# A change to a kernel

A Trainium2 kernel in Tile. Each change is traced through the code before it is run; then its result is given, and at the end why.

## The inputs

From the reference program:

~~~python
D_MODEL = 1024
BATCH = 1
SEQ = 512
DEPTH = 2
MLA_HEADS = 4
MLA_Q_LORA = 384
MLA_KV_LORA = 256
MLA_NOPE_DIM = 128
MLA_ROPE_DIM = 64
MLA_V_DIM = 128
MLA_WIDTH = MLA_HEADS * MLA_V_DIM
ROPE_THETA = 10000.0
Q_BLOCK = 128
MLSTM_HEADS = 4
MLSTM_HEAD_DIM = 64
MLSTM_WIDTH = MLSTM_HEADS * MLSTM_HEAD_DIM
MLSTM_CONV = 5
MLSTM_CHUNK = 64
FNET_GROUPS = 4
FNET_GROUP_DIM = 64
FNET_WIDTH = FNET_GROUPS * FNET_GROUP_DIM
MIX_WIDTH = MLA_WIDTH + MLSTM_WIDTH + FNET_WIDTH
IN_SPLITS = (MLA_Q_LORA, MLA_KV_LORA, MLA_ROPE_DIM, MLSTM_WIDTH, MLSTM_WIDTH, MLSTM_WIDTH, 4 * MLSTM_HEADS, FNET_WIDTH)
D_IN = MLA_Q_LORA + MLA_KV_LORA + MLA_ROPE_DIM + 3 * MLSTM_WIDTH + 4 * MLSTM_HEADS + FNET_WIDTH
D_FF = 2816
PLE_DIM = 256
EPS = 1e-6
kernel_name = 'hybrid_mla_mlstm_fnet_macaron_encoder'
~~~

The reference program's inputs, by name, type and shape:

~~~text
x: float32 [1, 512, 1024]
p: float32 [2, 1, 512, 256]
positions: int32 [1, 512]
ffn1_norm: float32 [2, 1024]
ffn1_w_gate: float32 [2, 1024, 2816]
ffn1_w_up: float32 [2, 1024, 2816]
ffn1_w_down: float32 [2, 2816, 1024]
mix_norm: float32 [2, 1024]
w_in: float32 [2, 1024, 1744]
mla_q_norm: float32 [2, 384]
mla_w_uq: float32 [2, 384, 768]
mla_kv_norm: float32 [2, 256]
mla_w_ukv: float32 [2, 256, 1024]
mlstm_conv_w: float32 [2, 5, 256]
mlstm_conv_b: float32 [2, 256]
mlstm_w_q: float32 [2, 4, 64, 64]
mlstm_w_k: float32 [2, 4, 64, 64]
mlstm_i_bias: float32 [2, 2, 4]
mlstm_f_bias: float32 [2, 2, 4]
mlstm_head_norm: float32 [2, 256]
mlstm_skip: float32 [2, 256]
fnet_w: float32 [2, 4, 64, 64]
fnet_b: float32 [2, 256]
w_out: float32 [2, 1024, 1024]
ffn2_norm: float32 [2, 1024]
ffn2_w_gate: float32 [2, 1024, 2816]
ffn2_w_up: float32 [2, 1024, 2816]
ffn2_w_down: float32 [2, 2816, 1024]
ple_gate_norm: float32 [2, 1024]
ple_w_gate: float32 [2, 1024, 1024]
ple_w_proj: float32 [2, 256, 1024]
ple_post_norm: float32 [2, 1024]
final_norm: float32 [1024]
~~~

## The kernel

This version passes the check below. Parts that the changes do not touch are left out, as marked.

~~~python
import math
from contextlib import ExitStack
import numpy as np
import concourse.bass as bass
import concourse.tile as tile
from concourse import mybir
from concourse._compat import with_exitstack
F32 = mybir.dt.float32
F32R = mybir.dt.float32r
I32 = mybir.dt.int32
AF = mybir.ActivationFunctionType
ALU = mybir.AluOpType
AX = mybir.AxisListType
P = 128
L = 2
D = 1024
T = 512
NT = T // P
NK = D // P
DFF = 2816
NF = DFF // P
QL = 384
KVL = 256
NH = 4
PLE = 256
EPS = 1e-6
HALF = T // 2
NB = HALF + 2
CHUNK = 8 * P
MLA_SCALE = (128 + 64) ** -0.5
_G = {}
# ... lines 32 to 36 left out
GW = _off
NG = L * GW + 8
C_ID = 0
C_ID2 = C_ID + P
C_DFT = C_ID2 + 64
C_INV = C_DFT + 2 * P
C_SGN = C_INV + 1
C_N = C_SGN + 1
TWO_PI = 2.0 * math.pi
# ... lines 46 to 48 left out
CH = {}
_n = 0
def _chunks(name, count):
    global _n
    CH[name] = _n
    _n += count
# ... lines 55 to 68 left out
NCH = _n
@with_exitstack
def trunk(ctx: ExitStack, tc, xT, pT, pos, W, gains, cst, dftc, out):
    nc = tc.nc
    pools = lambda name, bufs, **kw: ctx.enter_context(tc.tile_pool(name=name, bufs=bufs, **kw))
# ... lines 74 to 76 left out
    wp = pools("wp", 3)
    sp = pools("sp", 2)
    ps = pools("ps", 4, space=bass.MemoryType.PSUM)
    def bank(tag="ps"):
        return ps.tile([P, T], F32, tag=tag, name=tag)
    mm = nc.tensor.matmul
    V, S, G = nc.vector, nc.scalar, nc.gpsimd
    gv = cp.tile([P, NG], F32, name="gv")
    nc.scalar.dma_start(gv, gains)
    cs = cp.tile([P, C_N], F32, name="cs")
    ident = cs[:, C_ID:C_ID + P]
    ones = cp.tile([P, 1], F32, name="ones")
    V.memset(ones, 1.0)
    identr = cp.tile([P, P], F32R, name="identr")
    ident2 = cp.tile([P, 64], F32R, name="ident2")
    mask = cp.tile([P, 2 * P], F32R, name="mask")
    def late_constants():
        S.copy(identr, ident)
        S.copy(ident2, cs[:, C_ID2:C_ID2 + 64])
        m = sp.tile([P, T], F32, tag="sq", name="m", bufs=1)[:, 0:2 * P]
        V.memset(m, 0.0)
        for d in range(2):
            b = m[:, d * P:(d + 1) * P]
            sgn = 1 if d == 0 else -1
            G.affine_select(b, b, pattern=[[sgn, P]], compare_op=ALU.is_ge, fill=-1e30, base=0, channel_multiplier=-sgn)
        S.copy(mask, m)
    def gcol(l, name, i=0):
        o, _ = _G[name]
        c = l * GW + o + i
        return gv[:, c:c + 1]
    def lo_of(lo, x, hi):
        V.tensor_tensor(lo, x, hi.bitcast(F32), op=ALU.subtract)
    def split(hi, lo, x):
        S.copy(hi, x)
        lo_of(lo, x, hi)
    ahead = {}
    def stream(l, c, width=CHUNK):
        if (l, c) in ahead:
            return ahead.pop((l, c))
        raw = wp.tile([P, width], F32, tag="wraw", name="wraw", bufs=3)
        nc.sync.dma_start(raw, W[l, c, :, 0:width])
        hi = wp.tile([P, width], F32R, tag="whi", name="whi")
        lo = wp.tile([P, width], F32R, tag="wlo", name="wlo")
        split(hi, lo, raw)
        return hi, lo
    def mm3(o, wh, wl, xh, xl, first, last):
        mm(o, wh, xh, start=first, stop=False)
        mm(o, wh, xl, start=False, stop=False)
        mm(o, wl, xh, start=False, stop=last)
    def rsqrt(y, v, n):
        s = sp.tile([P, n], I32, tag="rs_i", name="rs_i")
        V.tensor_single_scalar(s, v.bitcast(I32), 1, op=ALU.arith_shift_right)
        g = sp.tile([P, n], I32, tag="rs_g", name="rs_g")
        V.tensor_scalar(g, s, -1.0, 1597463007.0, op0=ALU.mult, op1=ALU.add)
        g = g.bitcast(F32)
        for i in range(3):
            a = sp.tile([P, n], F32, tag="rs_a", name="rs_a")
            V.scalar_tensor_tensor(a, g, -0.5, g, op0=ALU.mult, op1=ALU.mult)
            V.tensor_tensor(a, a, v, op=ALU.mult)
            t = y if i == 2 else sp.tile([P, n], F32, tag="rs_y", name="rs_y")
            V.scalar_tensor_tensor(t, a, 1.5, g, op0=ALU.add, op1=ALU.mult)
            g = t
    class Norm:
        def __init__(self, n):
            self.n, self.acc = n, None
        def add(self, x):
            if self.acc is None:
                self.acc = sp.tile([P, T], F32, tag="sqacc", name="sqacc")
                S.activation(self.acc, x, AF.Square)
            else:
                sq = sp.tile([P, T], F32, tag="sq", name="sq", bufs=1)
                S.activation(sq, x, AF.Square)
                V.tensor_tensor(self.acc, self.acc, sq, op=ALU.add)
        def tok(self):
            pt = bank("pm")
            for c in range(NT):
                mm(pt[:, c:c + 1], self.acc[:, c * P:(c + 1) * P], ones, start=True, stop=True)
            var = sp.tile([P, NT], F32, tag="var", name="var")
            V.tensor_scalar(var, pt[:, 0:NT], 1.0 / self.n, EPS, op0=ALU.mult, op1=ALU.add)
            r = sp.tile([P, NT], F32, tag="rtok", name="rtok", bufs=4)
            rsqrt(r, var, NT)
            return r
        def bc(self, r, scale=1.0):
            pb = bank("pm")
            for c in range(NT):
                mm(pb[:, c * P:(c + 1) * P], r[:, c:c + 1].to_broadcast([P, P]), ident, start=True, stop=True)
            rb = sp.tile([P, T], F32, tag="rbc", name="rbc", bufs=3)
            S.activation(rb, pb, AF.Copy, scale=scale)
            return rb
    cosT = cp.tile([P, T], F32, name="cosT")
    sinT = cp.tile([P, T], F32, name="sinT")
    def rope_tables():
        def tile(tag, dt=F32, bufs=None):
            return sp.tile([P, T], dt, tag=tag, name="rope", bufs=bufs)
# ... lines 171 to 178 left out
        V.tensor_scalar(k, k, big, None, op0=ALU.add)
# ... lines 180 to 182 left out
        V.tensor_scalar(k1, k, big1, None, op0=ALU.add)
        V.tensor_scalar(k1, k1, -big1, None, op0=ALU.add)
        k0 = tile("sqacc")
        V.tensor_tensor(k0, k, k1, op=ALU.subtract)
        for m, cc in ((k1, _c1), (k0, _c1), (k1, _c2), (k0, _c2), (k, _c3)):
            V.scalar_tensor_tensor(r, m, -cc, r, op0=ALU.mult, op1=ALU.add)
        V.tensor_scalar(r, r, math.pi, -math.pi, op0=ALU.min, op1=ALU.max)
        sn = tile("sq", bufs=1)
        S.activation(sn, r, AF.Sin)
        S.activation(r, r, AF.Sin, scale=0.5)
        V.tensor_scalar(sinT, sn, cs[:, C_SGN:C_SGN + 1], None, op0=ALU.mult)
        V.tensor_tensor(r, r, r, op=ALU.mult)
        V.tensor_scalar(cosT, r, -2.0, 1.0, op0=ALU.mult, op1=ALU.add)
    h = hp.tile([P, NK, T], F32, name="h")
    class Stage:
        def __init__(self, g):
            self.g, self.norm = g, Norm(D)
            self.hi, self.lo = [None] * NK, [None] * NK
        def chunk(self, m, norm=True):
            xh = xp.tile([P, T], F32R, tag="xh", name="xh", bufs=NK)
            S.activation(xh, h[:, m], AF.Copy, scale=self.g(m))
            xl = xp.tile([P, T], F32R, tag="xl", name="xl", bufs=NK)
            V.scalar_tensor_tensor(xl, h[:, m], self.g(m), xh.bitcast(F32), op0=ALU.mult, op1=ALU.subtract)
            self.hi[m], self.lo[m] = xh, xl
            if norm:
                self.norm.add(h[:, m])
        def finish(self):
            self.rt = self.norm.tok()
            self.rb = self.norm.bc(self.rt)
    def blocks(o, hi, lo, st, base=0):
        for k in range(NK):
            b = slice((base + k) * P, (base + k + 1) * P)
            mm3(o, hi[:, b], lo[:, b], st.hi[k], st.lo[k], k == 0, k == NK - 1)
    def ffn(l, cgu, cd, st, nxt, first=False):
        with tc.tile_pool(name="ap", bufs=2) as ap:
            acts, todo = [], []
            def gated(pg, pu):
                t = ap.tile([P, T], F32, tag="t", name="t")
                V.tensor_tensor(t, pg, st.rb, op=ALU.mult)
                S.activation(t, t, AF.Silu)
                a = ap.tile([P, T], F32, tag="a", name="a")
                V.tensor_tensor(a, pu, t, op=ALU.mult)
                ah = ap.tile([P, T], F32R, tag="ah", name="ah", bufs=NF)
                al = ap.tile([P, T], F32R, tag="al", name="al", bufs=NF)
                split(ah, al, a)
                acts.append((ah, al))
            for f in range(NF):
                ps2 = []
                for i in range(2):
                    wh, wl = stream(l, cgu + 2 * f + i)
                    ps2.append(bank("pm" if i else "ps"))
                    blocks(ps2[i], wh, wl, st)
                todo.append(ps2)
                if f == 1:
                    st.finish()
                if f >= 1:
                    for x in todo:
                        gated(*x)
                    todo = []
                if first and f == 3:
                    late_constants()
                    rope_tables()
            cur, at = None, -1
            for m in range(NK):
                py = bank("pm" if m % 2 else "ps")
                for f in range(NF):
                    b = m * NF + f
                    if b // 8 != at:
                        at = b // 8
                        cur = stream(l, cd + at)
                    c = slice((b % 8) * P, (b % 8 + 1) * P)
                    mm3(py, cur[0][:, c], cur[1][:, c], acts[f][0], acts[f][1], f == 0, f == NF - 1)
                y = ap.tile([P, T], F32, tag="t", name="t")
                V.tensor_tensor(y, py, st.rb, op=ALU.mult)
                V.scalar_tensor_tensor(h[:, m], y, 0.5, h[:, m], op0=ALU.mult, op1=ALU.add)
                nxt.chunk(m)
    def mix(l, st, nxt):
        with tc.tile_pool(name="mp", bufs=1) as mp:
            SLOTS = {"t2": 5, "tm": 3, "w1": 6, "sx": 4, "cx": 4, "m": 6, "hs": 2, "lat": 10}
            def t2(name, tag="t2", dt=F32):
                return mp.tile([P, T], dt, tag=tag, name=name, bufs=SLOTS[tag])
            def pair(name, tag):
                return t2(name + "h", tag, F32R), t2(name + "l", tag, F32R)
            def xpair():
                return (xp.tile([P, T], F32R, tag="xh", name="xh", bufs=NK),
                        xp.tile([P, T], F32R, tag="xl", name="xl", bufs=NK))
            def inT(i, tag="ps"):
                wh, wl = stream(l, CH["inT"] + i)
                pt = bank(tag)
                blocks(pt, wh, wl, st)
                return pt
            ys = [None] * NK
            def tokens(first, n, width):
                per = -(-NK // n)
                pns = [bank() for _ in range(NT)]
                for k in range(NK):
                    if k % per == 0:
                        wh, wl = stream(l, first + k // per, width * min(per, NK - k))
                    b = slice((k % per) * width, (k % per + 1) * width)
                    for c in range(NT):
                        ts = slice(c * P, (c + 1) * P)
                        xh, xl, pn = st.hi[k][:, ts], st.lo[k][:, ts], pns[c][:, 0:width]
                        mm(pn, xh, wh[:, b], start=k == 0, stop=False)
                        mm(pn, xh, wl[:, b], start=False, stop=False)
                        mm(pn, xl, wh[:, b], start=False, stop=k == NK - 1)
                return pns
            va = mp.tile([P, NT, NH, 65], F32, name="va")
            V.memset(va[:, :, :, 64:65], 1.0)
            g16 = mp.tile([P, NT, 16], F32, name="g16")
            o = l * GW + _G["ifb"][0]
            pns = tokens(CH["inN"], 3, 272)
            pmx = [inT(j, "pm") for j in range(2)]
            st.finish()
            for c in range(NT):
                V.scalar_tensor_tensor(g16[:, c], pns[c][:, 256:272], st.rt[:, c:c + 1], gv[:, o:o + 16],
                                       op0=ALU.mult, op1=ALU.add)
                S.activation(va[:, c, :, 0:64], pns[c][:, 0:256].rearrange("p (h d) -> p h d", d=64), AF.Copy,
                             scale=st.rt[:, c:c + 1])
            f8 = g16[:, :, 8:16]
            na = mp.tile([P, NT, 8], F32, name="na")
            V.scalar_tensor_tensor(na, f8, -1.0, f8, op0=ALU.mult, op1=ALU.min)
            S.activation(na, na, AF.Exp)
            S.activation(na, na, AF.Ln, bias=1.0)
            gp = mp.tile([P, NT, 2, 2, 32], F32, name="gp")
            V.memset(gp, 0.0)
            V.tensor_copy(gp[:, :, 0, :, 0:4], g16[:, :, 0:8].rearrange("p c (d h) -> p c d h", d=2))
            for d in range(2):
                V.scalar_tensor_tensor(gp[:, :, 1, d, 0:4], f8[:, :, 4 * d:4 * d + 4], 0.0, na[:, :, 4 * d:4 * d + 4],
                                       op0=ALU.min, op1=ALU.subtract)
            def row(name):
                return t2(name, "w1")[0:64]
            zrow = row("zrow")[:, 0:P]
            V.memset(zrow, 0.0)
            pq = bank("pm")
            for c in range(NT):
                nc.tensor.transpose(pq[:, c * P:(c + 1) * P], gp[:, c].rearrange("p q d h -> p (q d h)"), ident)
            iT, lfT = row("iT"), row("lfT")
            S.copy(iT, pq[0:64])
            V.tensor_copy(lfT, pq[64:128])
            mT, bT = row("mT"), row("bT")
            for d in range(2):
                q = slice(32 * d, 32 * d + 32)
                v = slice(None) if d == 0 else slice(None, None, -1)
                V.tensor_tensor_scan(mT[q, v], lfT[q, v], iT[q, v], 0.0, op0=ALU.add, op1=ALU.max)
                for c in range(NT):
                    bc, lc = bT[q, c * P:(c + 1) * P], lfT[q, c * P:(c + 1) * P]
                    V.tensor_tensor_scan(bc[:, v], zrow[q], lc[:, v], 0.0, op0=ALU.add, op1=ALU.add)
            mprev = mp.tile([64, NT], F32, name="mprev")
            V.memset(mprev, 0.0)
# ... lines 332 to 335 left out
            blm = mp.tile([64, NT], F32, name="blm")
            V.tensor_tensor(blm[0:32], b3[0:32, :, P - 1], m3[0:32, :, P - 1], op=ALU.subtract)
            V.tensor_tensor(blm[32:64], b3[32:64, :, 0], m3[32:64, :, 0], op=ALU.subtract)
            dec = mp.tile([64, NT], F32, name="dec")
            V.tensor_tensor(dec, blm, mprev, op=ALU.add)
            S.activation(dec, dec, AF.Exp)
            qhl = mp.tile([P, T], F32R, name="qhl")
            rhl = mp.tile([P, T], F32R, name="rhl")
            qa, qb = t2("qa"), t2("qb")
            V.tensor_tensor(iT, iT, bT, op=ALU.subtract)
            V.tensor_tensor(bT, bT, mT, op=ALU.subtract)
# ... lines 347 to 350 left out
            for q, z, w in ((qa, iT, blm), (qb[64:128], bT, mprev)):
                V.tensor_tensor(q[0:64].rearrange("p (c t) -> p c t", t=P), z.rearrange("p (c t) -> p c t", t=P),
                                w.unsqueeze(2).to_broadcast([64, NT, P]), op=ALU.add)
            cols = []
            for n, z in ((1, qa), (2, qb)):
                pq = bank("pm")
                w = 64 * n
                for c in range(NT):
                    nc.tensor.transpose(pq[:, c * w:(c + 1) * w], z[0:w, c * P:(c + 1) * P], ident[0:w, 0:w])
                src = pq[:, 0:NT * w].rearrange("p (c a d h) -> p c a d h", a=n, d=2, h=32)[:, :, :, :, 0:4]
                for a in range(n):
                    dst = mp.tile([P, NT, 2, 4], F32, name="col%d%d" % (n, a))
                    S.activation(dst, src[:, :, a], AF.Exp)
                    cols.append(dst)
            wsN, emN, wstN = cols
            pd = bank("pm")
            for j in range(4):
                for e in range(2):
                    r = 32 * (j // 2) + 2 * (j % 2) + e
                    mm(pd[64 * e:64 * e + 64, 4 * j:4 * j + 4], ident[0:64, r:r + 1].to_broadcast([64, 64]), dec,
                       start=True, stop=True)
            decN = mp.tile([P, 4, NT], F32, name="decN")
            V.tensor_copy(decN, pd[:, 0:16].rearrange("p (j c) -> p j c", c=NT))
            xc, xcs, sg = [], [], []
            for j in range(2):
                mx = t2("mx")
                V.tensor_tensor(mx, pmx[j], st.rb, op=ALU.mult)
                acc = t2("cacc")
                V.tensor_scalar(acc, mx, gcol(l, "cw", 2 * 2 + j), None, op0=ALU.mult)
                for i in (0, 1, 3, 4):
                    a, b = max(0, 2 - i), T - max(0, i - 2)
                    V.scalar_tensor_tensor(acc[:, a:b], mx[:, a + i - 2:b + i - 2], gcol(l, "cw", 2 * i + j), acc[:, a:b],
                                           op0=ALU.mult, op1=ALU.add)
                x1 = t2("xc", "sx")
                S.activation(x1, acc, AF.Silu, bias=gcol(l, "cb", j))
                hl = pair("xc", "cx")
                split(hl[0], hl[1], x1)
                V.tensor_scalar(x1, x1, gcol(l, "skip", j), None, op0=ALU.mult)
                xc.append(x1)
                xcs.append(hl)
            swh, swl = stream(l, CH["small"], 768)
            qT, kT, kN = [], [], []
            for j in range(2):
                for i, dst in ((0, qT), (1, kT)):
                    b = slice((2 * i + j) * P, (2 * i + j + 1) * P)
                    pt = bank("pm")
                    mm3(pt, swh[:, b], swl[:, b], xcs[j][0], xcs[j][1], True, True)
                    r = t2("qk", "m")
                    if i == 0:
                        S.activation(r, pt, AF.Copy, scale=0.125)
                    else:
                        S.copy(r, pt)
                    dst.append(r)
                b = slice((2 + j) * P, (3 + j) * P)
                pt = bank("pm")
                for c in range(NT):
                    ts = slice(c * P, (c + 1) * P)
                    mm3(pt[:, ts], xcs[j][0][:, ts], xcs[j][1][:, ts], swh[:, b], swl[:, b], True, True)
                r = t2("kN", "m")
                S.copy(r, pt)
                kN.append(r)
            Cst = [mp.tile([P, NT, 2, 65], F32, name="cst%d" % j) for j in range(2)]
            for d in range(2):
                order = (0, 1, 2) if d == 0 else (3, 2, 1)
                for j in range(2):
                    kw = t2("kw", "tm").rearrange("p (c h e) -> p c h e", c=NT, h=2)
                    V.tensor_tensor(kw, kN[j].rearrange("p (c h e) -> p c h e", c=NT, h=2),
                                    wsN[:, :, d, 2 * j:2 * j + 2].unsqueeze(3).to_broadcast([P, NT, 2, 64]), op=ALU.mult)
                    pu = bank("pm")
                    for i, c in enumerate(order):
                        for e in range(2):
                            mm(pu[64 * e:64 * e + 64, 65 * i:65 * i + 65], kw[:, c, e], va[:, c, 2 * j + e],
                               start=True, stop=True)
                    step = 1 if d == 0 else -1
                    for i, c in enumerate(order):
                        u = pu[:, 65 * i:65 * i + 65]
                        if i == 0:
                            V.tensor_copy(Cst[j][:, c + step, d], u)
                        else:
                            V.scalar_tensor_tensor(Cst[j][:, c + step, d], Cst[j][:, c, d],
                                                   decN[:, 2 * d + j, c:c + 1], u, op0=ALU.mult, op1=ALU.add)
            hs = [t2("hs", "hs") for _ in range(2)]
            for hd in range(NH):
                j, e = hd // 2, hd % 2
                er = slice(64 * e, 64 * e + 64)
                pS = bank("pm")
                for c in range(NT):
                    ts = slice(c * P, (c + 1) * P)
                    mm(pS[:, ts], kT[j][er, ts], qT[j][er, ts], start=True, stop=True)
                hN = mp.tile([P, 2, NT, 65], F32, tag="hN", name="hN", bufs=2)
                for d in range(2):
                    pr = bank("pm")
                    one = ident2[:, 32 * d + hd:32 * d + hd + 1].to_broadcast([P, P])
                    mm(pr, one, rhl, start=True, stop=False)
                    for c in range(NT):
                        ts = slice(c * P, (c + 1) * P)
                        mm(pr[:, ts], qhl[:, ts], one, start=False, stop=False)
                        mm(pr[:, ts], identr, mask[:, d * P:(d + 1) * P], start=False, stop=c == NT - 1)
                    E = t2("E", "tm")
                    S.activation(E, pr, AF.Exp)
                    V.tensor_tensor(E, E, pS, op=ALU.mult)
                    po = bank("pm")
                    for c in range(NT):
                        mm(po[:, 65 * c:65 * c + 65], E[:, c * P:(c + 1) * P], va[:, c, hd], start=True, stop=True)
                    cc = (1, 2, 3) if d == 0 else (0, 1, 2)
                    for c in cc:
                        mm(po[:, 260 + 65 * (c - cc[0]):260 + 65 * (c - cc[0]) + 65], qT[j][er, c * P:(c + 1) * P],
                           Cst[j][er, c, d], start=True, stop=True)
                    ti = t2("ti", "tm")[:, 0:195].rearrange("p (c v) -> p c v", v=65)
                    V.tensor_tensor(ti, po[:, 260:455].rearrange("p (c v) -> p c v", v=65),
                                    wstN[:, cc[0]:cc[0] + 3, d, hd].unsqueeze(2).to_broadcast([P, 3, 65]), op=ALU.mult)
                    pi3 = po[:, 0:260].rearrange("p (c v) -> p c v", v=65)
                    V.tensor_tensor(hN[:, d, cc[0]:cc[0] + 3], pi3[:, cc[0]:cc[0] + 3], ti, op=ALU.add)
                    lone = 0 if d == 0 else 3
                    S.copy(hN[:, d, lone], pi3[:, lone])
                den = sp.tile([P, 2, NT], F32, tag="den", name="den")
                V.scalar_tensor_tensor(den, hN[:, :, :, 64], -1.0, hN[:, :, :, 64], op0=ALU.mult, op1=ALU.max)
                V.tensor_tensor(den, den, emN[:, :, :, hd].rearrange("p c d -> p d c"), op=ALU.max)
                V.reciprocal(den, den)
                V.tensor_tensor(hN[:, :, :, 0:64], hN[:, :, :, 0:64], den.unsqueeze(3).to_broadcast([P, 2, NT, 64]),
                                op=ALU.mult)
                V.tensor_tensor(hs[j].rearrange("p (c e d) -> p c e d", c=NT, e=2)[:, :, e], hN[:, 0, :, 0:64],
                                hN[:, 1, :, 0:64], op=ALU.add)
            zs = [pair("z%d" % i, "lat") for i in range(2)]
            pns = tokens(CH["inF"], 2, 256)
            for c in range(NT):
                pn = pns[c]
                zh, zl = (z[:, (c % 2) * 256:(c % 2 + 1) * 256] for z in zs[c // 2])
                S.activation(zh, pn[:, 0:256], AF.Copy, scale=st.rt[:, c:c + 1])
                V.scalar_tensor_tensor(zl, pn[:, 0:256], st.rt[:, c:c + 1], zh.bitcast(F32),
                                       op0=ALU.mult, op1=ALU.subtract)
            dh, dl = [], []
            for i in range(2):
                raw = wp.tile([P, NT * NB], F32, tag="wraw", name="wraw", bufs=3)
                nc.sync.dma_start(raw, dftc[i])
                a = wp.tile([P, NT * NB], F32R, tag="whi", name="whi")
                b = wp.tile([P, NT * NB], F32R, tag="wlo", name="wlo")
                split(a, b, raw)
                dh.append(a)
                dl.append(b)
            fw = mp.tile([P, 2 * P], F32, name="fw")
            nc.sync.dma_start(fw, W[l, CH["small"], :, 512:768])
            pm = bank()
            for j in range(2):
                for i in range(2):
                    b = slice((2 * j + i) * P, (2 * j + i + 1) * P)
                    mm(pm[:, b], cs[:, C_DFT + i * P:C_DFT + (i + 1) * P], fw[:, j * P:(j + 1) * P], start=True, stop=True)
            mh, ml = pair("m", "lat")
            split(mh, ml, pm)
            for j in range(2):
                E2 = []
                for i in range(2):
                    mb = slice((2 * j + i) * P, (2 * j + i + 1) * P)
                    pu = bank()
                    for c in range(NT):
                        b = slice(c * NB, (c + 1) * NB)
                        zb = slice((c % 2) * 256 + j * P, (c % 2) * 256 + (j + 1) * P)
                        zh, zl = zs[c // 2]
                        mm3(pu[:, 0:NB], zh[:, zb], zl[:, zb], dh[i][:, b], dl[i][:, b], c == 0, c == NT - 1)
                    uh, ul = pair("u", "lat")
                    split(uh[:, 0:NB], ul[:, 0:NB], pu[:, 0:NB])
                    pe = bank()
                    mm3(pe[:, 0:NB], mh[:, mb], ml[:, mb], uh[:, 0:NB], ul[:, 0:NB], True, True)
                    E2.append(pe)
                os = t2("os")
                S.copy(os[:, 0:NB], E2[1][:, 0:NB])
                y = t2("yf")
                fb = gcol(l, "fb", j)
                V.scalar_tensor_tensor(y[:, 0:HALF + 1], E2[0][:, 0:HALF + 1], fb, os[:, 0:HALF + 1],
                                       op0=ALU.add, op1=ALU.subtract)
                V.scalar_tensor_tensor(y[:, T - 1:HALF:-1], E2[0][:, 1:HALF], fb, os[:, 1:HALF],
                                       op0=ALU.add, op1=ALU.add)
                ys[6 + j] = pair("y", "cx")
                split(*ys[6 + j], y)
            def latent(first, n, gname, width, scale=1.0):
                nm = Norm(width)
                fs, out = [], []
                for j in range(n):
                    pt = inT(first + j)
                    f = t2("lat")
                    V.tensor_tensor(f, pt, st.rb, op=ALU.mult)
                    nm.add(f)
                    fs.append(f)
                rb = nm.bc(nm.tok(), scale)
                for j, f in enumerate(fs):
                    V.scalar_tensor_tensor(f, f, gcol(l, gname, j), rb, op0=ALU.mult, op1=ALU.mult)
                    out.append(pair("lat", "lat"))
                    split(*out[j], f)
                return out
            def rope(src):
                rot = t2("rot")
                for q in range(4):
                    nc.scalar.dma_start(rot[32 * q:32 * q + 32], src[32 * (q ^ 1):32 * (q ^ 1) + 32])
                V.tensor_tensor(src, src, cosT, op=ALU.mult)
                V.tensor_tensor(rot, rot, sinT, op=ALU.mult)
                V.tensor_tensor(src, src, rot, op=ALU.add)
                hl = pair("rope", "w1")
                split(*hl, src)
                return hl
            ck = latent(4, 2, "kvn", KVL)
            pt = inT(6)
            kr = t2("kr")
            V.tensor_tensor(kr, pt, st.rb, op=ALU.mult)
            krh, krl = rope(kr)
            cq = latent(7, 3, "qn", QL, MLA_SCALE)
            for j in range(2):
                pt = inT(2 + j)
                s = t2("sg", "sx")
                V.tensor_tensor(s, pt, st.rb, op=ALU.mult)
                S.activation(s, s, AF.Sigmoid)
                sg.append(s)
            for j in range(2):
                h4 = hs[j].rearrange("p (g d) -> p g d", d=64)
                hv = t2("hv", "tm")
                S.activation(hv, hs[j], AF.Square)
                ssq = sp.tile([P, 2 * NT], F32, tag="ssq", name="ssq")
                V.tensor_reduce(ssq, hv.rearrange("p (g d) -> p g d", d=64), axis=AX.X, op=ALU.add)
                V.tensor_scalar(ssq, ssq, 1.0 / 64, EPS, op0=ALU.mult, op1=ALU.add)
                rr = sp.tile([P, 2 * NT], F32, tag="rr", name="rr")
                rsqrt(rr, ssq, 2 * NT)
                V.tensor_tensor(h4, h4, rr.unsqueeze(2).to_broadcast([P, 2 * NT, 64]), op=ALU.mult)
                pt = bank("pm")
                for c in range(NT):
                    nc.tensor.transpose(pt[:, c * P:(c + 1) * P], hs[j][:, c * P:(c + 1) * P], ident)
                y = t2("ym", "tm")
                V.scalar_tensor_tensor(y, pt, gcol(l, "hn", j), xc[j], op0=ALU.mult, op1=ALU.add)
                V.tensor_tensor(y, y, sg[j], op=ALU.mult)
                ys[4 + j] = pair("y", "sx")
                split(*ys[4 + j], y)
            def up(wh, wl, base, src):
                pt = bank()
                for j in range(len(src)):
                    b = slice((base + j) * P, (base + j + 1) * P)
                    mm3(pt, wh[:, b], wl[:, b], src[j][0], src[j][1], j == 0, j == len(src) - 1)
                return pt
            def ups(hd):
                wh, wl = stream(l, CH["ukq"] + hd, 640)
                k, q = xpair(), xpair()
                split(*k, up(wh, wl, 0, ck))
                split(*q, up(wh, wl, 2, cq))
                return k, q
            def rotary():
                wh, wl = stream(l, CH["uqr"], 768)
                for i in range(2):
                    f = t2("f")
                    S.copy(f, up(wh, wl, 3 * i, cq))
                    yield rope(f)
            def values():
                wh, wl = stream(l, CH["ukvv"])
                for c in range(NT):
                    pt = bank()
                    ts = slice(c * P, (c + 1) * P)
                    for j in range(2):
                        b = slice(j * T, (j + 1) * T)
                        mm3(pt, ck[j][0][:, ts], ck[j][1][:, ts], wh[:, b], wl[:, b], j == 0, j == 1)
                    v = xpair()
                    split(*v, pt)
                    yield v
            def scores(hd, k, q):
# ... lines 610 to 612 left out
                for c in range(NT):
# ... lines 614 to 620 left out
                    mx = sp.tile([P, 1], F32, tag="mxs", name="mxs", bufs=4)
                    V.tensor_reduce(mx, pS, axis=AX.X, op=ALU.max, negate=True)
                    pr = t2("prob", "m")
                    sm = sp.tile([P, 1], F32, tag="sms", name="sms", bufs=4)
                    S.activation(pr, pS, AF.Exp, bias=mx, accum_out=sm)
                    V.reciprocal(sm, sm)
                    dg = mp.tile([P, P], F32, tag="dg", name="dg", bufs=NT)
# ... lines 628 to 652 left out
            for m in range(NK):
                wh, wl = stream(l, CH["out"] + m)
                po = bank("pm" if m % 2 else "ps")
                ks = (6, 7, 4, 5, 0, 1, 2, 3)
                for i, k in enumerate(ks):
                    b = slice(k * P, (k + 1) * P)
                    mm3(po, wh[:, b], wl[:, b], ys[k][0], ys[k][1], i == 0, i == NK - 1)
                V.tensor_tensor(h[:, m], h[:, m], po, op=ALU.add)
                nxt.chunk(m)
    def ple(l, st, nxt):
        with tc.tile_pool(name="pp", bufs=2) as pp:
            raw = wp.tile([P, 2 * T], F32, tag="wraw", name="wraw", bufs=3)
            nc.sync.dma_start(raw, pT[l])
            ph = wp.tile([P, 2 * T], F32R, tag="whi", name="whi")
            pl = wp.tile([P, 2 * T], F32R, tag="wlo", name="wlo")
            split(ph, pl, raw)
            nm = Norm(D)
            es = []
            wj = None
            for m in range(NK):
                if m % 4 == 0:
                    wj = stream(l, CH["proj"] + m // 4)
                pe = bank("pm" if m % 2 else "ps")
                for j in range(2):
                    b = slice((2 * (m % 4) + j) * P, (2 * (m % 4) + j + 1) * P)
                    mm3(pe, wj[0][:, b], wj[1][:, b], ph[:, j * T:(j + 1) * T], pl[:, j * T:(j + 1) * T], j == 0, j == 1)
                e = pp.tile([P, T], F32, tag="e", name="e", bufs=NK)
                S.copy(e, pe)
                nm.add(e)
                es.append(e)
            st.finish()
            rb = nm.bc(nm.tok())
            for m in range(NK):
                V.scalar_tensor_tensor(es[m], es[m], gcol(l, "post", m), rb, op0=ALU.mult, op1=ALU.mult)
            for m in range(NK):
                gh, gl = stream(l, CH["gate"] + m)
                pg = bank("pm" if m % 2 else "ps")
                blocks(pg, gh, gl, st)
                t = pp.tile([P, T], F32, tag="t", name="t")
                V.tensor_tensor(t, pg, st.rb, op=ALU.mult)
                s = pp.tile([P, T], F32, tag="s", name="s")
                S.activation(s, t, AF.Sigmoid)
                V.tensor_tensor(s, s, es[m], op=ALU.mult)
                V.tensor_tensor(h[:, m], h[:, m], s, op=ALU.add)
                nxt(m)
    def stage(l, name):
        return Stage(lambda m: gcol(l, name, m))
    st = stage(0, "ffn1")
    for m in range(NK):
        nc.scalar.dma_start(h[:, m], xT[:, m])
        st.chunk(m, norm=False)
        if m in (0, 2, 4):
            c = CH["f1gu"] + m // 2
            ahead[0, c] = stream(0, c)
    nc.scalar.dma_start(cs, cst)
    for m in range(NK):
        st.norm.add(h[:, m])
    for l in range(L):
        s_mix, s_f2, s_pl = stage(l, "mix"), stage(l, "ffn2"), stage(l, "pleg")
        ffn(l, CH["f1gu"], CH["f1d"], st, s_mix, l == 0)
        mix(l, s_mix, s_f2)
        ffn(l, CH["f2gu"], CH["f2d"], s_f2, s_pl)
        if l + 1 < L:
            st = stage(l + 1, "ffn1")
            ple(l, s_pl, st.chunk)
        else:
            nm = Norm(D)
            ple(l, s_pl, lambda m: nm.add(h[:, m]))
            rb = nm.bc(nm.tok())
            for m in range(NK):
                V.scalar_tensor_tensor(h[:, m], h[:, m], gv[:, L * GW + m:L * GW + m + 1], rb, op0=ALU.mult, op1=ALU.mult)
                (nc.sync if m % 2 else nc.scalar).dma_start(out[:, m], h[:, m])
def _lhs(w):
    k, m = w.shape
    return w.reshape(k // P, P, m // P, P).transpose(2, 1, 0, 3).reshape(m // P, P, k)
def _rhs(w):
    k, n = w.shape
    return w.reshape(k // P, P, n).transpose(1, 0, 2).reshape(P, -1)
def _cols(v):
    return v.reshape(-1, P).T
def _pack(a):
    W = np.zeros((L, NCH, P, CHUNK), np.float32)
    gains = np.zeros((P, NG), np.float32)
    for l in range(L):
        def put(name, i, blk):
            W[l, CH[name] + i, :, :blk.shape[1]] = blk
# ... lines 739 to 748 left out
        cq, ckv, kr, mx, mv, mo, mif, fin = (w[:, o[i]:o[i + 1]] for i in range(8))
# ... lines 750 to 753 left out
        tiles = _lhs(np.concatenate([mx, mo, ckv, kr, kr, cq], 1))
        for i in range(10):
            put("inT", i, tiles[i])
# ... lines 757 to 794 left out
def _constants():
    cst = np.zeros((P, C_N), np.float64)
    cst[:, C_ID:C_ID + P] = np.eye(P)
    cst[:, C_ID2:C_ID2 + 64] = np.tile(np.eye(64), (2, 1))
# ... lines 799 to 811 left out
def kernel(**inputs):
# ... lines 813 to 826 left out
    args = [nc.dram_tensor(f"in_{n}", v.shape, mybir.dt.from_np(v.dtype), kind="ExternalInput").ap()
            for n, v in arrays.items()]
    args.append(nc.dram_tensor("out_0", (P, NK, T), F32, kind="ExternalOutput").ap())
# ... lines 830 to 835 left out
~~~

## The check

Each version is built for the chip and then run in the instruction-level simulator with its race detector on. The run must end, and the outputs must be finite and agree with the reference within bounds. A version can fail by a data race, a semaphore race, a deadlock, NaN or inf, wrong values, a read of memory that it has not written, or a refusal by the build. The simulator fills memory that was never written with NaN and refuses most reads of bytes that still belong to an earlier tile. Tile gives a tile its slot at its first write; tiles of one tag take their slots in the order in which the code first writes them, while other ready work may be reordered; a deadlock over slots is found when the kernel is built.

## Change 1, to the kernel above

~~~diff
--- before.py
+++ after.py
@@ -206,8 +206,9 @@
             self.hi[m], self.lo[m] = xh, xl
             if norm:
                 self.norm.add(h[:, m])
-        def finish(self):
+        def tok(self):
             self.rt = self.norm.tok()
+        def bc(self):
             self.rb = self.norm.bc(self.rt)
     def blocks(o, hi, lo, st, base=0):
         for k in range(NK):
@@ -216,6 +217,7 @@
     def ffn(l, cgu, cd, st, nxt, first=False):
         with tc.tile_pool(name="ap", bufs=2) as ap:
             acts, todo = [], []
+            ready = 2 if first else 0
             def gated(pg, pu):
                 t = ap.tile([P, T], F32, tag="t", name="t")
                 V.tensor_tensor(t, pg, st.rb, op=ALU.mult)
@@ -232,10 +234,12 @@
                     wh, wl = stream(l, cgu + 2 * f + i)
                     ps2.append(bank("pm" if i else "ps"))
                     blocks(ps2[i], wh, wl, st)
+                    if 2 * f + i == ready:
+                        st.tok()
+                    if 2 * f + i == ready + 1:
+                        st.bc()
                 todo.append(ps2)
-                if f == 1:
-                    st.finish()
-                if f >= 1:
+                if 2 * f + 1 > ready:
                     for x in todo:
                         gated(*x)
                     todo = []
@@ -272,7 +276,7 @@
                 blocks(pt, wh, wl, st)
                 return pt
             ys = [None] * NK
-            def tokens(first, n, width):
+            def tokens(first, n, width, after=()):
                 per = -(-NK // n)
                 pns = [bank() for _ in range(NT)]
                 for k in range(NK):
@@ -285,19 +289,21 @@
                         mm(pn, xh, wh[:, b], start=k == 0, stop=False)
                         mm(pn, xh, wl[:, b], start=False, stop=False)
                         mm(pn, xl, wh[:, b], start=False, stop=k == NK - 1)
+                    if k in after:
+                        after[k]()
                 return pns
             va = mp.tile([P, NT, NH, 65], F32, name="va")
             V.memset(va[:, :, :, 64:65], 1.0)
             g16 = mp.tile([P, NT, 16], F32, name="g16")
             o = l * GW + _G["ifb"][0]
-            pns = tokens(CH["inN"], 3, 272)
+            pns = tokens(CH["inN"], 3, 272, {3: st.tok, 6: st.bc})
             pmx = [inT(j, "pm") for j in range(2)]
-            st.finish()
             for c in range(NT):
                 V.scalar_tensor_tensor(g16[:, c], pns[c][:, 256:272], st.rt[:, c:c + 1], gv[:, o:o + 16],
                                        op0=ALU.mult, op1=ALU.add)
                 S.activation(va[:, c, :, 0:64], pns[c][:, 0:256].rearrange("p (h d) -> p h d", d=64), AF.Copy,
                              scale=st.rt[:, c:c + 1])
+            plat = [inT(4), inT(5)]
             f8 = g16[:, :, 8:16]
             na = mp.tile([P, NT, 8], F32, name="na")
             V.scalar_tensor_tensor(na, f8, -1.0, f8, op0=ALU.mult, op1=ALU.min)
@@ -318,7 +324,7 @@
                 nc.tensor.transpose(pq[:, c * P:(c + 1) * P], gp[:, c].rearrange("p q d h -> p (q d h)"), ident)
             iT, lfT = row("iT"), row("lfT")
             S.copy(iT, pq[0:64])
-            V.tensor_copy(lfT, pq[64:128])
+            S.copy(lfT, pq[64:128])
             mT, bT = row("mT"), row("bT")
             for d in range(2):
                 q = slice(32 * d, 32 * d + 32)
@@ -371,6 +377,7 @@
                        start=True, stop=True)
             decN = mp.tile([P, 4, NT], F32, name="decN")
             V.tensor_copy(decN, pd[:, 0:16].rearrange("p (j c) -> p j c", c=NT))
+            plat += [inT(6), inT(7)]
             xc, xcs, sg = [], [], []
             for j in range(2):
                 mx = t2("mx")
@@ -445,7 +452,7 @@
                     for c in range(NT):
                         ts = slice(c * P, (c + 1) * P)
                         mm(pr[:, ts], qhl[:, ts], one, start=False, stop=False)
-                        mm(pr[:, ts], identr, mask[:, d * P:(d + 1) * P], start=False, stop=c == NT - 1)
+                    mm(pr, identr, mask[:, d * P:(d + 1) * P].unsqueeze(1).to_broadcast([P, NT, P]), start=False, stop=True)
                     E = t2("E", "tm")
                     S.activation(E, pr, AF.Exp)
                     V.tensor_tensor(E, E, pS, op=ALU.mult)
@@ -472,9 +479,17 @@
                 V.tensor_tensor(hs[j].rearrange("p (c e d) -> p c e d", c=NT, e=2)[:, :, e], hN[:, 0, :, 0:64],
                                 hN[:, 1, :, 0:64], op=ALU.add)
             zs = [pair("z%d" % i, "lat") for i in range(2)]
-            pns = tokens(CH["inF"], 2, 256)
+            wf = [stream(l, CH["inF"] + i) for i in range(2)]
             for c in range(NT):
-                pn = pns[c]
+                pn = bank()
+                ts = slice(c * P, (c + 1) * P)
+                for k in range(NK):
+                    b = slice((k % 4) * 256, (k % 4 + 1) * 256)
+                    wh, wl = wf[k // 4]
+                    xh, xl = st.hi[k][:, ts], st.lo[k][:, ts]
+                    mm(pn[:, 0:256], xh, wh[:, b], start=k == 0, stop=False)
+                    mm(pn[:, 0:256], xh, wl[:, b], start=False, stop=False)
+                    mm(pn[:, 0:256], xl, wh[:, b], start=False, stop=k == NK - 1)
                 zh, zl = (z[:, (c % 2) * 256:(c % 2 + 1) * 256] for z in zs[c // 2])
                 S.activation(zh, pn[:, 0:256], AF.Copy, scale=st.rt[:, c:c + 1])
                 V.scalar_tensor_tensor(zl, pn[:, 0:256], st.rt[:, c:c + 1], zh.bitcast(F32),
@@ -522,16 +537,16 @@
                                        op0=ALU.add, op1=ALU.add)
                 ys[6 + j] = pair("y", "cx")
                 split(*ys[6 + j], y)
-            def latent(first, n, gname, width, scale=1.0):
-                nm = Norm(width)
-                fs, out = [], []
-                for j in range(n):
-                    pt = inT(first + j)
+            def latent_in(pts, width):
+                nm, fs = Norm(width), []
+                for pt in pts:
                     f = t2("lat")
                     V.tensor_tensor(f, pt, st.rb, op=ALU.mult)
                     nm.add(f)
                     fs.append(f)
-                rb = nm.bc(nm.tok(), scale)
+                return nm, fs
+            def latent_out(fs, rb, gname):
+                out = []
                 for j, f in enumerate(fs):
                     V.scalar_tensor_tensor(f, f, gcol(l, gname, j), rb, op0=ALU.mult, op1=ALU.mult)
                     out.append(pair("lat", "lat"))
@@ -547,18 +562,24 @@
                 hl = pair("rope", "w1")
                 split(*hl, src)
                 return hl
-            ck = latent(4, 2, "kvn", KVL)
-            pt = inT(6)
+            nk, fk = latent_in(plat[0:2], KVL)
+            plat += [inT(8)]
+            rk = nk.tok()
+            plat += [inT(9)]
             kr = t2("kr")
-            V.tensor_tensor(kr, pt, st.rb, op=ALU.mult)
+            V.tensor_tensor(kr, plat[2], st.rb, op=ALU.mult)
             krh, krl = rope(kr)
-            cq = latent(7, 3, "qn", QL, MLA_SCALE)
+            ck = latent_out(fk, nk.bc(rk), "kvn")
+            nq, fq = latent_in(plat[3:6], QL)
+            po = [inT(2)]
+            rq = nq.tok()
+            po += [inT(3)]
             for j in range(2):
-                pt = inT(2 + j)
                 s = t2("sg", "sx")
-                V.tensor_tensor(s, pt, st.rb, op=ALU.mult)
+                V.tensor_tensor(s, po[j], st.rb, op=ALU.mult)
                 S.activation(s, s, AF.Sigmoid)
                 sg.append(s)
+            cq = latent_out(fq, nq.bc(rq, MLA_SCALE), "qn")
             for j in range(2):
                 h4 = hs[j].rearrange("p (g d) -> p g d", d=64)
                 hv = t2("hv", "tm")
@@ -676,25 +697,31 @@
                 for j in range(2):
                     b = slice((2 * (m % 4) + j) * P, (2 * (m % 4) + j + 1) * P)
                     mm3(pe, wj[0][:, b], wj[1][:, b], ph[:, j * T:(j + 1) * T], pl[:, j * T:(j + 1) * T], j == 0, j == 1)
+                if m == 3:
+                    st.tok()
+                if m == 6:
+                    st.bc()
                 e = pp.tile([P, T], F32, tag="e", name="e", bufs=NK)
                 S.copy(e, pe)
                 nm.add(e)
                 es.append(e)
-            st.finish()
-            rb = nm.bc(nm.tok())
-            for m in range(NK):
-                V.scalar_tensor_tensor(es[m], es[m], gcol(l, "post", m), rb, op0=ALU.mult, op1=ALU.mult)
+            pgs = []
             for m in range(NK):
                 gh, gl = stream(l, CH["gate"] + m)
-                pg = bank("pm" if m % 2 else "ps")
-                blocks(pg, gh, gl, st)
-                t = pp.tile([P, T], F32, tag="t", name="t")
-                V.tensor_tensor(t, pg, st.rb, op=ALU.mult)
-                s = pp.tile([P, T], F32, tag="s", name="s")
-                S.activation(s, t, AF.Sigmoid)
-                V.tensor_tensor(s, s, es[m], op=ALU.mult)
-                V.tensor_tensor(h[:, m], h[:, m], s, op=ALU.add)
-                nxt(m)
+                pgs.append(bank("pm" if m % 2 else "ps"))
+                blocks(pgs[m], gh, gl, st)
+                if m == 0:
+                    r = nm.tok()
+                if m == 1:
+                    rb = nm.bc(r)
+                for i in ((), (0, 1), (m,))[min(m, 2)]:
+                    V.scalar_tensor_tensor(es[i], es[i], gcol(l, "post", i), rb, op0=ALU.mult, op1=ALU.mult)
+                    t = pp.tile([P, T], F32, tag="t", name="t")
+                    V.tensor_tensor(t, pgs[i], st.rb, op=ALU.mult)
+                    S.activation(t, t, AF.Sigmoid)
+                    V.tensor_tensor(t, t, es[i], op=ALU.mult)
+                    V.tensor_tensor(h[:, i], h[:, i], t, op=ALU.add)
+                    nxt(i)
     def stage(l, name):
         return Stage(lambda m: gcol(l, name, m))
     st = stage(0, "ffn1")
~~~

### Trace

1. Hunks, in order.
- `Stage.finish` is split into `tok` (one "pm" bank, tags var, rtok) and `bc` (one "pm" bank, tag rbc).
- `ffn`: `ready`, and `tok`/`bc` are called between weight blocks; the condition for `gated` changes.
- `tokens` gains `after`; the inN call passes `{3: st.tok, 6: st.bc}` and the later `finish` goes.
- `plat = [inT(4), inT(5)]` is added after the g16/va loop: two "ps" banks.
- `lfT` is copied by ScalarE instead of VectorE.
- `plat += [inT(6), inT(7)]` is added after decN: two more "ps" banks.
- The mask matmul becomes one, with a broadcast moving operand over `pr`.
- FNet's `tokens` call becomes two streams and one `pn = bank()` per c.
- `latent` is split into `latent_in` and `latent_out`; inT(8), inT(9), inT(2), inT(3) are spread between them (tags ps, lat, rbc, rtok).
- `ple`: `tok`/`bc` move into the loops; `pgs` is kept; the tile `s` goes and the gate stays in `t`.

2. `ffn`. With first, `ready` is 2. At f=0 the indices are 0 and 1: no call, `todo` gets one entry, and 1 > 2 is false. At f=1, i=0 gives index 2 and `tok`; i=1 gives 3 and `bc`. Then 3 > 2, so both entries are gated after `st.rb` exists. Without first, `ready` is 0: `tok` and `bc` both run in f=0, and 1 > 0 gates it at once. At f=21 there is only gating. Do the "pm" banks suffice? At f=1 two hold block products (f=0 and f=1, i=1), and `tok` and `bc` take one each: four at most, and `tok`'s bank is read by `var` without any later work. Closed.

3. Does `st.norm.acc` exist before the earlier `tok`? For stage 0 the loop `st.norm.add(h[:, m])` precedes `ffn`; for the others `nxt.chunk(m)` has run for all eight m. Closed by those lines.

4. `tokens` for inN: at k=3 `tok` runs and at k=6 `bc`, both on "pm"; four "ps" banks are held by `pns`. Then pmx takes two "pm". The c loop reads `st.rt` after it was written. Its reads free all four `pns` banks. So `inT(4)` and `inT(5)` can get "ps" slots: 2 of 4 are held.

5. `S.copy(lfT, pq[64:128])`: fp32 from PSUM to an SBUF tile of 64 partitions. The PSUM page of the Trainium skill lets ScalarE read PSUM at any dtype. The source and destination start at partitions 64 and 0, both quadrant starts, as with the removed VectorE copy. It is written before the scans read `lfT`. No fault shows.

6. Mask matmul. `pr` is [128, 512]; the moving operand is [128, 4, 128] with a step of 0 in dim 1, 512 columns, one bank. Dim 0 still steps one partition. The accumulation: `one, rhl` starts the whole bank, the four qhl matmuls add over quarters, and the last adds the mask to all 512 with `stop=True`. Column c*128+t gets mask column t for each c, the same sums as before. Operand shapes differ in rank with equal column counts; nothing printed refuses that. The values are right.

7. "ps" banks from decN on. `ps = pools("ps", 4, ...)` and `bank` passes no bufs, so the tag "ps" has 4 slots. `inT(i, tag="ps")` uses the default for 4, 5, 6 and 7. After `plat += [inT(6), inT(7)]` all four slots are held by `plat[0..3]`. Which lines read them? `latent_in(plat[0:2], KVL)`, `V.tensor_tensor(kr, plat[2], ...)` and `latent_in(plat[3:6], QL)`. All stand after the FNet part. From decN to the FNet part the mLSTM code asks only for `bank("pm")`, so nothing is disturbed there.

8. FNet part. At c=0 `pn = bank()` asks for a fifth "ps" tile, first written by `mm(pn[:, 0:256], xh, wh[:, b], start=k == 0, ...)`. It needs the slot of `plat[0]`. That slot is free only after `V.tensor_tensor(f, pt, st.rb, op=ALU.mult)` in `latent_in` has read it.

9. Can that read be moved ahead of the FNet part by the scheduler, since other ready work may be reordered? Its inputs are ready: `plat[0]` and `st.rb`. Its output is `f = t2("lat")`, whose slot comes from the tag "lat", 10 slots. Tiles of one tag are first written in code order. Earlier in "lat" come zs (2 pairs, 4 tiles), m (2 tiles) and four u pairs (8 tiles): 14 tiles before `f`. So `f` is the 15th of the tag in this layer.

10. The first "lat" tile, `zh` of `zs[0]`, is written by `S.activation(zh, pn[:, 0:256], AF.Copy, ...)`, which needs `pn` of c=0. The chain is: pn waits for the slot of `plat[0]`; its release waits for `f`; `f` waits for the "lat" order behind zh; zh waits for pn. This is a cycle. Capacity alone points the same way: `f` as the 15th tile of 10 slots needs z or u tiles to be released, and those wait on `pn`, `pm = bank()` and `pu = bank()`, all of tag "ps".

11. Another way to free a "ps" slot: `plat[2]` is read into `kr = t2("kr")`, of tag "t2" with 5 slots. Could that run early and free a slot? "ps" tiles take slots as any of the four is released, so this is asked. Before `kr` in tag "t2" come `os` and `yf` of the FNet part, first written by `S.copy(os[:, 0:NB], E2[1][:, 0:NB])`, which follows pe, pu and pn. So `kr` is behind FNet too. `plat[3]` goes to the third `latent_in` tile in "lat", later still. None of the four slots can be freed before pn is written.

12. Remaining places. `wf` holds two of the whi/wlo slots (wp has 3 from `pools("wp", 3)`); dh[0] takes the third and dh[1] waits for `wf[0]`, which is released by the pn matmuls, so that alone would be fine. After `latent_in(plat[0:2])`, `inT(8)` and `inT(9)` have slots in written order. Tag rtok has 4 and rbc 3: st, rk, rq and st.rb, two more; both fit.

13. `ple`: `st.tok` at m=3 and `bc` at m=6 precede the gate loop. At gate m=0 only `nm.tok`; at m=1 `rb`, then i=0 and 1; from m=2, i=m. All eight are covered once, and `nxt(i)` follows the update of `h[:, i]`. "sqacc" has 2 slots: s_pl's is done at m=3 and nm's at gate m=0, before the next stage's. Overwriting xh tiles by `nxt` at slot i waits for all gate blocks, while `t` has 2 slots, and `pgs` "ps" and "pm" have 4 each. The next stage's xh needs the old xh[0] free only after gate block 7; h, t and banks are released by DVE before `nxt`'s first write, so no block waits on it. Closed.

14. Weighing: step 10 with step 11 gives a cycle over slots in `mix`, in layer 0, on every schedule, found at the build's slot allocation. The only other doubt is the operand rank of step 6, where nothing printed supports a refusal. The forecast is a deadlock: four "ps" banks held by `plat` across an FNet part that needs a "ps" bank before any of them can be read.

Verdict before the run: it deadlocks (chance of passing: 3 in 100).

### Result

The version deadlocked.

~~~text
DeadlockException: Deadlock detected!
Tile ps_3346 (needed by I-3347, InstMatmult from kernel.py::490) is waiting for a slot of tag 'ps' (without tag= or offset=, a tile's tag is its name) of pool 'ps' (bufs=4); all of that tag's slots are held by ps_2764, ps_2795, ps_2908, ps_2939.
Tile whi_3462 (needed by I-3464, InstTensorCopy from kernel.py::110) is waiting for a slot of tag 'whi' (without tag= or offset=, a tile's tag is its name) of pool 'wp' (bufs=3); all of that tag's slots are held by whi_3336, whi_3342, whi_3456.
Tile wraw_3721 (needed by I-3722, InstDMACopy from kernel.py::117) is waiting for a slot of tag 'wraw' (without tag= or offset=, a tile's tag is its name) of pool 'wp' (bufs=3); all of that tag's slots are held by wraw_3460, wraw_3588, wraw_3645.
If the tiles on a line above must be live at the same time, raise bufs= for their tag or give some of them another tag.
  line 857, in kernel: with _tile.TileContext(nc) as tc:
~~~

## Trying a fix

Steps 8 and 11 found it: `ps_3346` is FNet's first `pn`; `ps_2764`, `ps_2795`, `ps_2908` and `ps_2939` are `plat[0..3]`. One correction: `t2("lat")` has tag `t2`, so `os` and `yf` order it. FNet needs banks outside `ps`; `pm` has four, free after the heads.

~~~diff
--- before.py
+++ after.py
@@ -482,5 +482,5 @@
             wf = [stream(l, CH["inF"] + i) for i in range(2)]
             for c in range(NT):
-                pn = bank()
+                pn = bank("pm")
                 ts = slice(c * P, (c + 1) * P)
                 for k in range(NK):
@@ -506,5 +506,5 @@
             fw = mp.tile([P, 2 * P], F32, name="fw")
             nc.sync.dma_start(fw, W[l, CH["small"], :, 512:768])
-            pm = bank()
+            pm = bank("pm")
             for j in range(2):
                 for i in range(2):
@@ -517,5 +517,5 @@
                 for i in range(2):
                     mb = slice((2 * j + i) * P, (2 * j + i + 1) * P)
-                    pu = bank()
+                    pu = bank("pm")
                     for c in range(NT):
                         b = slice(c * NB, (c + 1) * NB)
@@ -525,5 +525,5 @@
                     uh, ul = pair("u", "lat")
                     split(uh[:, 0:NB], ul[:, 0:NB], pu[:, 0:NB])
-                    pe = bank()
+                    pe = bank("pm")
                     mm3(pe[:, 0:NB], mh[:, mb], ml[:, mb], uh[:, 0:NB], ul[:, 0:NB], True, True)
                     E2.append(pe)
~~~

FNet no longer asks for `ps`, so `plat` may wait across it. In `pm` its peak is three banks, `E2[0]`, `pu` and `E2[1]`, of four; the PSUM total stays eight. Afterwards `fk` and `kr` free `ps` banks for `inT(8)`, `inT(9)`, `inT(2)` and `inT(3)`. The five `t2` slots hold `fk`, `kr`, `rot` and one `fq` until `ck` or `rope` releases some. The broadcast mask matmul and the left-out lines remain the smaller risks. Chance of passing: 87 in 100.

The patched version passed the check.

The pass confirms that asking `pm` for FNet's banks ends the slot cycle; no chip ran it, and the four edits were tested only together. It cures the fault for the check. FNet's banks now follow those of the heads in the tag `pm`; in change 1 they were of another tag. The try's peak of three banks is too high for what must be held at once: `split` reads the second `pu` before the matmuls that write `E2[1]`, so two banks suffice for `E2`. The `pn` tiles can fill all four `pm` slots, and each is released by its own reads. "`fk` and `kr` free `ps` banks" covers three; the fourth can come from `fq`'s read of `plat[3]`. Reading `plat[0:2]` and `plat[2]` before FNet is another place.

## Why change 1 failed

The rule is the message's: a tile waits while "all of that tag's slots are held". It decides the case together with the written order of first writes within a tag, which keeps a reader's output tile from being written ahead of earlier tiles of its tag.

Before the change no `ps` product was kept across FNet. `latent` called `inT` and wrote `f` from its bank directly after, and the `kr` read stood next to `inT(6)`. FNet's `tokens` call could therefore hold all four banks itself and release them in the loop that follows.

On a chip. The build stops while the instructions are being ordered, so no program exists and nothing reaches a chip.

The trace in hindsight. Step 7, and step 11's argument from `os` and `yf`, hold and decide it. Step 9's "whose slot comes from the tag "lat"" is false: `t2(name, tag="t2")` makes "lat" only the name. So step 10's "lat" order and its 15th tile of 10 slots fall away. The cycle stands, through `os` and `yf` as step 11 has it for `kr`. Step 11 makes the same slip where it puts the tile that reads `plat[3]` in "lat": that tile is of tag `t2` too, and still comes after `os` and `yf`. Step 2's "At f=21 there is only gating" is false: two `stream` and `blocks` calls still run there, with indices 42 and 43. Step 8's "It needs the slot of `plat[0]`" is too narrow, since any of the four would serve. The patched version keeps the mask broadcast of step 6 and the `ple` order of step 13, so those doubts are settled for this check.

To carry over. When products are issued early and kept in a tag's slots, count the tiles held at the next request of that tag, and check whether their readers can run before it, given the written order of the tags that the readers write. Take each tag from the helper's parameters, not from the name passed to it.
